# A change to a kernel

A Trainium2 kernel in raw Bass. Each change is traced through the code before it is run; then its result is given, and at the end why.

## The inputs

From the reference program:

~~~python
D_MODEL = 1024
BATCH = 1
SEQ = 1024
DEPTH = 1
GRID_W = 64
CTX_LEN = 256
HEAD_DIM = 64
W_SC = D_MODEL // 4
W_NA = D_MODEL // 2
NA_HEADS = W_NA // HEAD_DIM
W_CF = D_MODEL // 4
D_MIX = W_SC + W_NA + W_CF
SC_K = 3
CF_K = 31
NA_ROWS = 8
NA_COLS = 16
NORM_EPS = 1e-6
LN_EPS = 1e-5
PROJ_SIZES = [W_SC] * 4 + [W_NA] * 4 + [W_CF] * 3
PROJ_SPLITS = [int(s) for s in np.cumsum(PROJ_SIZES)[:-1]]
D_PROJ = int(sum(PROJ_SIZES))
_first_inputs = first_inputs
_narrow_inputs = first_inputs
A_HEADS = 4
A_HEAD_DIM = 64
A_WIDTH = A_HEADS * A_HEAD_DIM
IDX_HEADS = 4
IDX_DIM = 64
TOPK_MAX = 256
B_GROUPS = 4
B_WIDTH = 256
B_GROUP_DIM = B_WIDTH // B_GROUPS
CHUNK = 128
C_HEADS = 4
C_HEAD_DIM = 32
C_V_DIM = 2 * C_HEAD_DIM
C_WIDTH = C_HEADS * C_V_DIM
N_BRANCH = 3
D_FF = 4 * D_MODEL
Q_BLOCK = 128
EPS = 1e-6
NEG = -1e30
N_IN = sum(IN_SIZES)
_first_inputs_2 = second_inputs
_narrow_inputs_2 = second_inputs
BRANCH_WIDTH = 512
ATTN_HEADS = 8
ATTN_KV_HEADS = 2
WINDOW = 128
def setup_inputs(seed=0):
    out = dict(first_inputs(seed))
    for name, value in second_inputs(seed + 1).items():
        if name != "x":
            out[name + "_2"] = value
    for name, value in third_inputs(seed + 2).items():
        if name != "x":
            out[name + "_3"] = value
    return out
def setup_inputs(seed=0):
    import zlib
    import numpy as np
    out = dict(_drawn_inputs(seed))
    spreads = {}
    factors = {'ctx': 8.0, 'c_ctx': 8.0, 'diff_lambda_2': 26.744, 'attn_sinks_3': 6.074, 'ssd_D_3': 7.962}
    for name, (base, spread) in spreads.items():
        noise = np.random.default_rng([zlib.crc32(name.encode()), seed]).standard_normal(out[name].shape)
        drawn = base * np.exp(spread * noise) if base else spread * noise
        out[name] = __import__('jax').numpy.asarray(drawn.astype(out[name].dtype))
    for name, factor in factors.items():
        out[name] = (out[name] * factor).astype(out[name].dtype)
    return out
~~~

## The kernel

This version passes the check below. Parts that the changes do not touch are left out, as marked.

~~~python
from contextlib import ExitStack
from itertools import chain
import numpy as np
import concourse.bass as bass
from concourse import mybir
ALU = mybir.AluOpType
ACT = mybir.ActivationFunctionType
F32 = mybir.dt.float32
BF16 = mybir.dt.bfloat16
I32 = mybir.dt.int32
F32R = mybir.dt.float32r
AX = mybir.AxisListType.X
NEG = -1.0e30
D = 1024
S = 1024
NT = 8
KT = 8
class Lane:
    def __init__(self, e, sem, passed, chunks=None):
        self.e, self.sem, self.passed, self.chunks = e, sem, passed, chunks
        self.n, self.prev = 0, None
    def wait_ge(self, sem, value):
        if self.passed.get(sem.num, 0) < value:
            self.e.wait_ge(sem, value)
            self.passed[sem.num] = value
    def own(self):
        if self.prev is not None:
            self.wait_ge(*self.prev)
    def all_of(self, events):
        for sem, value in events:
            self.wait_ge(sem, value)
    def step(self):
        self.n += 1
        self.prev = (self.sem, self.n)
        return self.sem, 1
    def give(self, sig):
        sig.n += 1
        self.prev = (sig.sem, sig.n)
        return sig.sem, 1
    def fill(self, u, last=True):
        u.bank.fills += 1
        u.full = self.prev = (u.bank.s_full, u.bank.fills)
        u.bank.open = not last
        return u.bank.s_full, 1
    def free(self, u):
        self.prev = u.free
        return u.bank.s_free, 1
class ChunksOf:
    def __init__(self):
        self.closes = self.split = 0
class Signal:
    def __init__(self, sem, n):
        self.sem, self.base, self.n = sem, n, n
    def at(self, k):
        return self.sem, self.base + k
class Bank:
    def __init__(self, p, name, cols):
        self.x = p.ctx.enter_context(p.nc.psum_tensor(name, [128, cols], F32))
        self.s_full, self.s_free = p.sem(f"full_{name}"), p.sem(f"free_{name}")
        self.fills = self.uses = 0
        self.open = False
    def take(self):
        return Unit(self)
class Unit:
    def __init__(self, bank):
        bank.uses += 1
        bank.open = True
        self.bank, self.x = bank, bank.x
        self.before, self.free = (bank.s_free, bank.uses - 1), (bank.s_free, bank.uses)
        self.full = None
    def close(self):
        self.bank.open = False
class Ring:
    def __init__(self, banks):
        self.banks, self.at = list(banks), 0
    def next(self, beside=None):
        i = next(j % len(self.banks) for j in range(self.at, self.at + len(self.banks))
                 if not (self.banks[j % len(self.banks)].open or beside and beside.bank is self.banks[j % len(self.banks)]))
        self.at = (i + 1) % len(self.banks)
        return self.banks[i].take()
class Weight:
    def __init__(self, slot, buf, view, src, there, before):
        self.slot, self.buf, self.w, self.src, self.there, self.before = slot, buf, view, src, there, before
        self.done = None
class Chunk:
    def __init__(self, p, src, kt, cols, slots):
        self.src, self.kt, self.cols, self.slots = src.rearrange("(k p) c -> p k c", p=128), kt, cols, slots
        self.before = [b for i in slots for b in p.slast[i]]
        self.there = [p.expect(f"slot_{i}") for i in slots]
        use, free = p.closes + 2 * len(p.announced), max([b.closed for b in self.before])
        self.at = max(p.chunks[-1].at if p.chunks else 0, min(use, max(free + 1, use - 3)))
        p.nsplit += len(slots)
        self.count, self.done, self.closed = p.nsplit, None, None
    def size(self):
        return self.kt * self.cols // len(self.slots)
    def block(self, buf, k, c, n=128):
# ... lines 97 to 101 left out
class Stage:
    def __init__(self):
        self.U, self.K = {}, {}
class Prog:
    def __init__(self, nc, ctx, a):
        self.nc, self.ctx, self.a = nc, ctx, a
        self.sems, self.signals, self.loads = {}, {}, {}
        self.n = 0
        self.places = {}
        engines = {"T": nc.tensor, "V": nc.vector, "A": nc.scalar, "G": nc.gpsimd}
        names = {"T": "pe", "V": "dve", "A": "act", "G": "pool"}
        passed = {k: {} for k in engines}
        self.sp = Lane(nc.sync, None, {})
        chunks = {k: ChunksOf() for k in engines}
        self.lanes = [{k: Lane(e, None if k == "T" else self.sem(f"{names[k]}_{strand}"), passed[k], chunks[k])
                       for k, e in engines.items()} for strand in ("first", "second", "third")]
        self.wchunks = []
# ... lines 119 to 122 left out
    def sig(self, name):
        old = self.signals.get(name)
        self.signals[name] = Signal(self.sem(name), old.n if old else 0)
        return self.signals[name]
# ... lines 127 to 131 left out
    def sb(self, ctx, shape, dt=F32):
        self.n += 1
        place = -(-self.nc.sbuf_base // 32) * 32
        buf = ctx.enter_context(self.nc.sbuf_tensor(f"t{self.n}", shape, dt))
        self.places[buf.name] = place
        return buf
    def rounded(self, buf, shape, skip=0, dt=F32R):
        self.n += 1
        return self.nc.alloc_sbuf_tensor_at(f"t{self.n}", shape, dt, offset=self.places[buf.name] + skip)
# ... lines 141 to 145 left out
    def weight(self, src, kt, cols):
        i = self.slot()
        buf = self.wbuf[i]
        view = buf[:, :, :].rearrange("p k c -> p (k c)")[:, 0:kt * cols].rearrange("p (k c) -> p k c", k=kt)
        w = Weight(i, buf, view, src.rearrange("(k p) c -> p k c", p=128), self.expect(f"weight_{i}"), self.wlast[i])
        self.wlast[i] = w
        self.wchunks.append(w)
        return w
# ... lines 154 to 159 left out
        for L in self.lanes[0].values():
            L.chunks.closes = L.chunks.split = 0
        self.raw = self.rounded(self.wbuf[0], [128, 4, 1024], 0, F32)
        self.low, self.high = [self.rounded(self.wbuf[0], [128, 4, 1024], q) for q in (0, 16384)]
# ... lines 164 to 167 left out
        self.s_whigh, self.s_wlow = self.sig("weight_high"), self.sig("weight_low")
    def leave_slots(self):
        self.wlast = [max((self.slast[q + j][0] for j in range(2)), key=lambda c: c.closed) for q in (0, 2, 0, 2)]
        self.wat = min(0, 1, key=lambda i: self.wlast[i].closed)
# ... lines 172 to 199 left out
    def sp_weights(self, upto=None):
        while self.wloaded < (len(self.wchunks) if upto is None else upto):
            w = self.wchunks[self.wloaded]
            if w.before is not None:
                self.sp.wait_ge(*w.before.done)
            if w.src is not None:
                self.nc.sync.dma_start(w.w, w.src).then_inc(w.there[0], 16)
            self.wloaded += 1
# ... lines 208 to 210 left out
    p.wloaded, p.wat, p.wlast = 0, 0, [None] * 4
# ... lines 212 to 219 left out
    p.xt = p.sb(ctx, [128, NT, D])
    p.hT = p.sb(ctx, [128, KT, S])
# ... lines 222 to 244 left out
def mm(T, out, pairs, start=True, stop=True):
    n = len(pairs)
    for i, (a, b) in enumerate(pairs):
        ins = T.e.matmul(out, a, b, start=start and i == 0, stop=stop and i == n - 1, skip_group_check=True)
    return ins
# ... lines 250 to 258 left out
def split(x, c):
    return x.rearrange("p (h c) -> p h c", c=c)
# ... lines 261 to 276 left out
    for _ in steps:
        pass
def rest(n):
    for _ in range(n):
        yield
def pe_split_T(p, s, T, name, src, cols, ready, h=None, also=None):
# ... lines 283 to 304 left out
def pe_split_N(p, s, T, name, src, cols, ready, h=None, also=None):
# ... lines 306 to 329 left out
def act_splits(p, A):
    for c in due(p, A):
        n = c.size()
        for q, i in enumerate(c.slots):
            for b in c.before:
                A.wait_ge(*b.done)
            A.wait_ge(*c.there[q])
            A.e.activation(p.high[:, i, 0:n], p.raw[:, i, 0:n], ACT.Copy).then_inc(*A.give(p.s_whigh))
# ... lines 338 to 347 left out
def on_split_T(p, s, name, cols, L, empty, splits=None):
# ... lines 349 to 355 left out
def on_split_N(p, s, name, L, empty, splits=None):
# ... lines 357 to 377 left out
class Norm:
    def __init__(self, p, name, n, x, ready, junk, bufs, dest, g=None, last_g=None, loaded=(), wait=(), pair=False,
                 after=None, spilled=None):
        self.spilled = spilled
        self.n, self.x, self.ready, self.junk, self.bufs, self.dest = n, x, ready, junk, bufs, dest
        self.g, self.last_g, self.loaded, self.wait, self.pair = g, last_g, loaded, wait, pair
        self.after = after
        self.steps = 5 if last_g is not None else 3
        self.U, self.K = {}, {}
        of = "context" if after is not None else "norm"
        self.s_sq2, self.s_root2, self.s_scaled = [p.sig(f"{of}_{x}") for x in ("squares", "root", "scaled")]
        if last_g is not None:
            self.s_sq1, self.s_root1, self.s_x = p.sig("last_squares"), p.sig("last_root"), p.sig("last_scaled")
        if pair:
            self.s_high = p.sig("norm_high")
# ... lines 393 to 409 left out
def dve_norm(N, t, k, p, V):
# ... lines 411 to 432 left out
    if k == N.steps - 1 and N.pair:
        for h in range(2):
            u = N.U[t, h]
            high, low = [d[:, h * 4:h * 4 + 4, t, :] for d in N.dest]
# ... lines 437 to 446 left out
        a.activation(N.junk, x, ACT.Square, accum_out=p.sm[:, t:t + 1]).then_inc(*A.give(N.s_sq1))
# ... lines 448 to 454 left out
        a.activation(N.junk, x, ACT.Square, accum_out=p.sm[:, 8 + t:9 + t]).then_inc(*A.give(N.s_sq2))
# ... lines 456 to 475 left out
class Branches:
    def __init__(self, p, order, kt, cols, gate_src, weight_src, outs):
        self.order, self.kt, self.cols, self.gate_src, self.weight_src, self.outs = order, kt, cols, gate_src, weight_src, outs
        self.U = {}
        self.t_out = [p.expect(f"gate_out_{i % len(outs)}") for i in range(48)]
        self.s_high, self.s_rest, self.s_parts = p.sig("branch_high"), p.sig("first_branch_rest"), p.sig("branch_parts")
        self.pieces = [(ch, br, h, c) for ch in range(D // cols) for br in order for h in range(2)
                       for c in range(cols // 128)]
    def gate(self, g):
        return self.gate_src(self.order[g // 8], g % 8)
    def parts(self, y, low, high, ahead=1):
        self.y, self.low, self.high, self.ahead = y, low, high, ahead
# ... lines 488 to 491 left out
        self.free = [events for _, events in more] + [[self.t_out[48 - len(bufs) + q]] for q in range(len(bufs))]
        self.begin, self.first = p.ends(), len(p.chunks) - len(p.announced)
        self.t_in = [p.expect(f"gate_in_{i % len(self.bufs)}") for i in range(48)]
        self.s_gate, self.s_sum = p.sig("gate"), p.sig("branch_added")
        self.added, n = {}, 0
# ... lines 497 to 505 left out
        ch, _, h, c = self.pieces[i]
# ... lines 507 to 538 left out
def pool_first_rest(B, G, rows, n=0):
# ... lines 540 to 546 left out
        ch, br, h, c = B.pieces[i]
# ... lines 548 to 553 left out
    for i, (ch, br, h, c) in enumerate(B.pieces):
# ... lines 555 to 586 left out
    for i, (ch, br, h, c) in enumerate(B.pieces):
# ... lines 588 to 626 left out
def sp_products(p, B, SP, beside):
    n, per = len(B.bufs), 2 * B.cols // 128
    for i, (ch, br, h, c) in enumerate(B.pieces):
        j = (B.order.index(br) * 8 + ch * (B.cols // 128) + c) * 2 + h
        SP.wait_ge(*B.t_out[j])
        if i >= n:
            SP.wait_ge(*(B.s_sum.at(B.added[i - n]) if i - n in B.added else B.U[i - n].free))
# ... lines 634 to 646 left out
def pe_out(p, B, o, T, src, marks, after):
    n, first, four, all_parts = marks
    for ch in range(4):
        w = p.chunk(src[:, ch * 256:ch * 256 + 256], KT, 256)
        def rows(t, ks):
            ts = slice(t * 128, t * 128 + 128)
# ... lines 653 to 657 left out
        if ch == 0:
            T.wait_ge(*B.s_mparts.at(first))
# ... lines 660 to 663 left out
        for t in range(NT):
            ahead = ch == 0 and t < 4
# ... lines 666 to 669 left out
            rows(t, range(n if ahead else 0, KT)).then_inc(*T.fill(o.U[ch, t]))
# ... lines 671 to 679 left out
    off, at = {}, 0
# ... lines 681 to 686 left out
    at, m = p.off[name]
# ... lines 688 to 690 left out
def block1(p):
    with ExitStack() as c1:
        s = Stage()
        s.qT, s.kT = [p.sb(c1, [128, 4, S]) for _ in range(2)]
        s.vv, s.gg = [p.sb(c1, [128, NT, 512]) for _ in range(2)]
        s.aT, s.cT = [p.sb(c1, [128, 2, S]) for _ in range(2)]
        s.kcT = p.sb(c1, [128, 4, 256])
        s.vc = p.sb(c1, [128, 2, 512])
        s.modT = p.sb(c1, [128, 4, 8])
        s.ab = p.sb(c1, [128, 4, 4])
        s.t1024 = p.sb(c1, [128, 2, 1024])
# ... lines 702 to 704 left out
        s.hcT = s.aT[:, :, :].rearrange("p a b -> p (a b)").rearrange("p (k c) -> p k c", k=KT)
        s.hcp = [p.rounded(s.gg, [128, KT, 256], 4 * 512 * 4), p.rounded(s.aT, [128, KT, 256])]
        p.h = (tiled(p.rounded(p.xt, [128, KT, S])), tiled(p.rounded(p.hT, [128, KT, S])))
        with ExitStack() as c2:
# ... lines 709 to 713 left out
            s.rc = p.sb(c2, [128, 8])
            s.tb = [p.sb(c2, [128, 9, 64]) for _ in range(3)]
# ... lines 716 to 722 stand in the diff
    s.ctx_in = s.vv[:, 0:4, :].rearrange("p (t a) b -> p t (a b)", t=2)
    s.rows = s.gg[0:2, 0:4, :].rearrange("p a b -> p (a b)")
    s.t_x = [p.expect(f"x{t}") for t in range(NT)]
    s.t_ctx = [p.expect(f"y{t}") for t in range(2)]
    s.grow, s.brow = [x[0:1, :, :].rearrange("p a b -> p (a b)") for x in (s.vc, s.kcT)]
    s.gw = [x[:, q:q + 2, :].rearrange("p a b -> p (a b)").rearrange("p (k c) -> p k c", k=KT)
# ... lines 729 to 733 left out
    s.N = Norm(p, "x", NT, p.xt, lambda t: [s.t_x[t]], s.junk, bufs, p.hT)
    s.Nc = Norm(p, "ctx", 2, s.ctx_in, lambda t: [s.t_ctx[t]], s.junk, bufs, s.hcT, after=s.N)
    s.s_mod, s.s_high, s.s_low = p.sig("row_block_modulated"), p.sig("row_block_high"), p.sig("row_block_rest")
# ... lines 737 to 739 left out
    act_modulate(p, s, p.lanes[0]["A"])
    pool_modulate(p, s, p.lanes[0]["G"])
# ... lines 742 to 748 stand in the diff
    for step, n in START:
        n = int(n)
        c = n // 2 if step == "W" else n
        if step == "N":
            s.N.round(n, pe_norm, p, T)
        if step == "C":
            s.Nc.round(n, pe_norm, p, T)
        if step == "W":
# ... lines 757 to 760 left out
            T.wait_ge(*w.there)
            T.wait_ge(*s.s_silu.at(2))
            u = s.U["rows", c]
            mm(T, u.x[0:2, (n % 2) * 256:(n % 2) * 256 + 256],
# ... lines 765 to 774 stand in the diff
            T.wait_ge(*s.U["rows", c].free)
            for q in range(4):
# ... lines 777 to 782 left out
def dve_modulate(p, s, V):
# ... lines 784 to 786 left out
    for step, n in START:
# ... lines 788 to 796 left out
        if step == "M":
# ... lines 798 to 802 left out
                    *(V.free(u) if q else V.step()))
            V.own()
# ... lines 805 to 833 stand in the diff
def act_modulate(p, s, A):
    a = A.e
# ... lines 836 to 838 left out
    for step, n in START:
        c = n = int(n)
        if step == "N":
            s.N.round(n, act_norm, p, A)
        if step == "C":
# ... lines 844 to 852 stand in the diff
    for step, n in START:
        if step == "N":
            s.N.round(int(n), pool_norm, p, G)
        if step == "C":
            s.Nc.round(int(n), pool_norm, p, G)
        if step == "A":
# ... lines 859 to 864 stand in the diff
            SP.e.dma_start(p.xt[:, t, :], p.a["x"][0, t * 128:t * 128 + 128, :]).then_inc(s.t_x[t][0], 16)
    p.sp_weights(1)
    x(0, 1)
    p.sp_weights(2)
# ... lines 869 to 875 left out
    SP.e.dma_start(s.brow, p.a["b_ada"][0:1, 2 * D:3 * D]).then_inc(s.t_brow[0], 16)
    p.sp_weights()
    for n in range(4):
# ... lines 879 to 885 stand in the diff
    s.s_bias, s.s_max, s.s_free = p.sig("bias_added"), p.sig("row_max"), p.sig("gate_used")
    s.s_taps, s.s_squares, s.s_croot, s.s_cf = (p.sig("taps_done"), p.sig("conformer_squares"), p.sig("conformer_root"),
                                                p.sig("conformer_silu"))
# ... lines 889 to 896 left out
def pe_project1(p, s, T):
# ... lines 898 to 901 left out
    for ch in range(2):
        run(pe_split_T(p, s, T, f"q{ch}", win[:, 1024 + ch * 256:1280 + ch * 256], 256, s.ready))
# ... lines 904 to 909 stand in the diff
        ins.then_inc(*T.fill(u))
    def context_values(ch, w):
# ... lines 912 to 918 left out
    for ch in range(2):
        run(pe_split_T(p, s, T, f"k{ch}", win[:, 1536 + ch * 256:1792 + ch * 256], 256, s.ready,
                       also=lambda c, w: context_keys(ch, c, w)))
    for ch in range(2):
        run(pe_split_N(p, s, T, f"v{ch}", win[:, 2048 + ch * 256:2304 + ch * 256], 256, s.ready,
                       also=lambda w: context_values(ch, w)))
    for h in range(2):
# ... lines 926 to 928 left out
        mm(T, u.x[:, :], [(p.ones[:, :], half(s.cT, c, h)) for c in range(2)]).then_inc(*T.fill(u))
    def variances(w):
        for h in range(2):
# ... lines 932 to 934 left out
            mm(T, u.x[:, :], [(p.ones[:, :], half(s.t1024, c, h)) for c in range(2)]).then_inc(*T.fill(u))
# ... lines 936 to 944 left out
def conformer_taps(p, s, V):
    v, x, cT = V.e, s.t1024, s.cT
    w, bc = vec(p, "conv_cf").rearrange("p (k c) -> p k c", c=2), vec(p, "conv_cf_b")
    V.own()
    for c in range(2):
        v.tensor_scalar(cT[:, c, :], x[:, c, :], w[:, 15, c:c + 1], bc[:, c:c + 1], ALU.mult, ALU.add).then_inc(*V.step())
        t = V.prev
        for k in range(31):
# ... lines 953 to 955 left out
            lo, hi = max(0, -sh), min(S, S - sh)
# ... lines 957 to 962 left out
    for _ in range(n):
# ... lines 964 to 969 left out
        s.K[name, c, h] = V.prev
    return empty
def dve_project1(p, s, V, V2):
    v, cT = V.e, s.cT
    run(on_section_T(s, "q", 256, times_gate(s, V2, s.t1024, "q")))
    taps = conformer_taps(p, s, V2)
    for ch in range(2):
        for c in range(2):
# ... lines 978 to 980 left out
            v.tensor_scalar(half(s.qT, ch * 2 + c, 1), u.x[:, :], 0.125, None, ALU.mult).then_inc(*V.free(u))
    for ch in range(2):
# ... lines 983 to 992 left out
    for ch in range(2):
        for t in range(0, NT, 2):
# ... lines 995 to 997 left out
            v.tensor_copy(s.vv[:, t, ch * 256:ch * 256 + 256], u.x[:, 0:256]).then_inc(*V.free(u))
# ... lines 999 to 1013 left out
    for h in range(2):
# ... lines 1015 to 1018 left out
        for c in range(2):
            v.tensor_tensor(half(cT, c, h), half(cT, c, h), b, ALU.mult).then_inc(*V2.step())
# ... lines 1021 to 1029 left out
def act_project1(p, s, A, A2):
# ... lines 1031 to 1036 left out
    for ch in range(2):
        for c in range(2):
            u = s.U[f"q{ch}", c, 0]
            A.wait_ge(*u.full)
            a.activation(half(s.qT, ch * 2 + c, 0), u.x[:, :], ACT.Copy, scale=0.125).then_inc(*A.free(u))
            closed(p, A, act_splits)
            closed(p, A, act_splits)
    for ch in range(2):
# ... lines 1045 to 1051 left out
    for ch in range(2):
        for t in range(1, NT, 2):
            u = s.U[f"v{ch}", t]
            A.wait_ge(*u.full)
            a.activation(s.vv[:, t, ch * 256:ch * 256 + 256], u.x[:, 0:256], ACT.Copy).then_inc(*A.free(u))
# ... lines 1057 to 1062 left out
    for h in range(2):
        A2.wait_ge(*s.U["mean", h].free)
        for c in range(2):
            a.activation(half(x, c, h), half(s.cT, c, h), ACT.Square).then_inc(*(A2.give(s.s_squares) if c else A2.step()))
    def gates(ch, tiles):
        for t in tiles:
            u = s.U[f"g{ch}", t]
            A.wait_ge(*u.full)
            a.activation(s.gg[:, t, ch * 256:ch * 256 + 256], u.x[:, 0:256], ACT.Silu).then_inc(*A.free(u))
# ... lines 1072 to 1095 left out
def sp_bias1(p, s, SP, n):
# ... lines 1097 to 1099 left out
    lo, hi = window_of(j)
# ... lines 1101 to 1103 left out
    SP.e.dma_start(s.tb[n % 3][:, 0:hi - lo, :], p.a["tb"][:, h, slot:slot + hi - lo, :]).then_inc(s.t_tb[n][0], 16)
def window_of(j):
    return min(max(2 * j - 4, 0), 8), min(max(2 * j - 3, 0), 8) + 8
def mix1(p, s):
# ... lines 1108 to 1118 stand in the diff
    nw = 64 * (hi - lo)
    us, qs = [], []
# ... lines 1121 to 1131 left out
    for i in range(2):
        mm(T, us[i].x[:, nw:nw + 256], [(qs[i], s.kcT[64 * i:64 * i + 64, ht, :])]).then_inc(*T.fill(us[i]))
def pe_attention1(p, s, T):
    s.pv = {}
    for ch in range(2):
# ... lines 1137 to 1143 left out
    for n in range(64):
        j, h = n // 8, n % 8
        lo, hi = window_of(j)
        nw = 64 * (hi - lo)
        P, PT = s.pb[n % 2], s.pt[n % 2]
# ... lines 1149 to 1163 left out
        cols = slice(h * 64, h * 64 + 64)
        pairs = [(PT[:, b, :], s.vv[:, lo // 2 + b, cols]) for b in range(4)]
# ... lines 1166 to 1173 left out
        mm(T, po.x[:, cols], pairs).then_inc(*T.fill(po, h == 7))
# ... lines 1175 to 1179 left out
def dve_scores1(p, s, V, n):
    v = V.e
    j, h = n // 8, n % 8
    lo, hi = window_of(j)
# ... lines 1184 to 1195 left out
def dve_attention1(p, s, V):
    v = V.e
    for n in range(64):
# ... lines 1199 to 1210 left out
        if h == 7:
# ... lines 1212 to 1216 left out
            if j:
                V.wait_ge(*s.U["o_turn", j - 1].full)
# ... lines 1219 to 1223 left out
            v.tensor_tensor(s.osb[:, :], s.osb[:, :], s.gg[:, j, :], ALU.mult).then_inc(*V.give(s.s_osb))
        if h == 0 and j % 2:
            u = s.U["o_turn", j - 1]
            V.wait_ge(*u.full)
            v.tensor_copy(s.qT[:, :, j * 128 - 128:j * 128], split(u.x[:, :], 128)).then_inc(*V.free(u))
        yield
def act_scores1(p, s, A, n):
    j, h = n // 8, n % 8
    lo, hi = window_of(j)
# ... lines 1233 to 1239 left out
def act_attention1(p, s, A):
    a = A.e
    def out_turned(j):
        u = s.U["o_turn", j]
        A.wait_ge(*u.full)
        a.activation(s.qT[:, :, j * 128:j * 128 + 128], split(u.x[:, :], 128), ACT.Copy).then_inc(*A.free(u))
    for n in range(64):
        j, h = n // 8, n % 8
        lo, hi = window_of(j)
# ... lines 1249 to 1252 left out
        if hi - lo > 8:
            a.activation(PT[0:64, 6, :], u.x[0:64, 256:384], ACT.Copy).then_inc(*A.step())
        a.activation(PT[:, 4:6, :], split(u.x[:, 0:256], 128), ACT.Copy).then_inc(*A.free(u))
        yield
# ... lines 1257 to 1262 stand in the diff
            out_turned(j - 1)
        yield
    out_turned(7)
def sp_attention1(p, s, SP):
    for n in range(3, 5):
        sp_bias1(p, s, SP, n)
    for n in range(64):
        yield
        if n % 2 and n + 1 < 64:
            sp_bias1(p, s, SP, n + 4)
# ... lines 1273 to 1278 stand in the diff
        yield from rest(2 * KT - 1)
        p.sp_chunks(p.nloaded + 1)
# ... lines 1281 to 1291 left out
def dve_branches1(p, s, V):
    v, aT = V.e, s.aT
# ... lines 1294 to 1310 left out
    def b_times(c, h, u):
        V.wait_ge(*u.full)
        V.wait_ge(*s.s_conv.at(2))
        v.tensor_tensor(half(aT, c, h), half(aT, c, h), u.x[:, :], ALU.mult).then_inc(*V.free(u))
# ... lines 1315 to 1319 left out
def act_branches1(p, s, A):
    for chunk in range(2):
        def first(c, h, u):
# ... lines 1323 to 1325 left out
        yield from on_split_T(p, s, f"h{chunk}", 128, A, first, act_splits)
        yield from on_split_T(p, s, f"c{chunk}", 128, A, nothing, act_splits)
    yield from on_split_T(p, s, "b", 256, A, nothing, act_splits)
    yield from on_split_T(p, s, "sg", 256, A, gate1(s, A, ACT.Silu, lambda c, h: [s.K["sg", 0, h] if c else s.s_conv.at(2)]),
# ... lines 1330 to 1357 stand in the diff
                                k == 0, k == len(o.pairs) - 1)
                ins.then_inc(*T.fill(u))
            if ch == 3:
                after(t)
    for w in o.ahead:
        w.done = T.prev
def dve_add_out(p, o, V, after):
# ... lines 1365 to 1382 stand in the diff
            for ch in chs:
                if ch == 0:
                    if t + 2 < NT:
                        tile(t + 2)
                    if t == 3:
                        weight(1)
                elif ch == 1 and t < 2:
                    weight(2 + t)
# ... lines 1391 to 1408 stand in the diff
def act_add_out(p, o, A, after, beside=None):
    a = A.e
    def weight(ch):
        A.wait_ge(*o.ahead[ch].there)
        if ch >= 2:
            A.wait_ge(*o.U[0, NT - 1].full)
# ... lines 1415 to 1427 stand in the diff
            weight(1)
    if beside:
        beside()
    weight(2)
    weight(3)
    for t in range(NT):
        after(t)
def out1(p, s, c2):
    s.tmp = [p.sb(c2, [128, 256])[:, :] for _ in range(2)]
    w0 = p.sb(c2, [128, KT, 256], F32R)
    s.gate, s.t_gate = p.sb(c2, [128, D]), p.expect("z2")
    s.fg, s.g2, b0, b1 = [s.kT[:, q, :] for q in range(4)]
# ... lines 1440 to 1448 stand in the diff
             spilled=t_spill)
    lane = p.lanes[0]
    ki = p.ki = Keys(p, s)
    pe_add_out(p, o, lane["T"], lambda t: N.round(t, pe_norm, p, lane["T"]))
    N.finish(pe_norm, p, lane["T"], beside=lambda i: pe_keys(p, ki, N, 0, range(2 * i, 2 * i + 2), lane["T"]))
    pe_keys_turned(p, ki, 0, lane["T"])
    pe_keys(p, ki, N, 1, range(KT), lane["T"])
    p.use_slots()
    for src, kt, cols in first2(p):
        p.announce(src, kt, cols)
    dve_add_out(p, o, lane["V"], lambda t: N.round(t, dve_norm, p, lane["V"]))
# ... lines 1460 to 1467 stand in the diff
    N.finish(pool_norm, p, lane["G"])
    pool_splits(p, lane["G"])
    sp_out1(p, s, ki, N, t_x, t_spill, p.sp)
    return [N.U[NT - 1, 1].free]
class Keys:
    def __init__(self, p, s):
        self.raw = p.rounded(s.t512b, [128, KT, 68], 0, F32)
        self.high, self.low = p.rounded(s.vc, [128, KT, 68]), p.rounded(s.kcT, [128, KT, 68])
        self.there, self.s_high, self.s_low = p.expect("y0"), p.sig("key_weights_high"), p.sig("key_weights_rest")
        self.rows, self.s_rows = s.t1024[0:68, 1, :], p.sig("key_rows")
        self.u, self.tiles = p.s.next(), p.s.next()
        self.half = []
        self.full = []
# ... lines 1481 to 1502 left out
def act_keys(ki, A):
    A.wait_ge(*ki.there)
    A.e.activation(ki.high[:, :, :], ki.raw[:, :, :], ACT.Copy).then_inc(*A.give(ki.s_high))
def pool_keys(ki, G):
    G.wait_ge(*ki.s_high.at(1))
# ... lines 1508 to 1523 stand in the diff
        SP.wait_ge(*N.s_x.at(t + 1))
        SP.e.dma_start(p.xd[t * 128:t * 128 + 128, :], p.xt[:, t, :]).then_inc(t_spill[t][0], 16)
# ... lines 1526 to 1546 left out
    s.th, s.begin = th, p.ends()
# ... lines 1548 to 1554 left out
    p.xt, p.hT = p.hT, p.xt
# ... lines 1556 to 1601 left out
def finish_branches2(p, s):
# ... lines 1603 to 1607 left out
    s.t_x = [p.expect(f"x{t}") for t in range(NT)]
    pe_products(p, B, one["T"])
    for ch in range(2):
# ... lines 1611 to 1614 left out
    def own_x(i):
        if i == 3:
            p.sp.all_of(B.begin)
        if i >= 16 and i % 4 == 0:
            t = i // 4 - 4
            p.sp.e.dma_start(p.hT[:, t, :], p.xd[t * 128:t * 128 + 128, :]).then_inc(s.t_x[t][0], 16)
# ... lines 1621 to 1637 left out
def pe_times_values(p, s, T, key, po, out, values, last):
    g, n = 0, len(s.parts[key])
    for j, (i, m, u) in enumerate(s.parts[key]):
        T.wait_ge(*u.free)
        PT = s.pt[i % len(s.pt)]
# ... lines 1643 to 1854 left out
    q.least, q.span, q.count, q.sign, q.T, q.need = [small[:, a:a + 6] for a in range(0, 36, 6)]
# ... lines 1856 to 1941 left out
        T, need, (tie, rank) = q.T[:, c:c + 1], q.need[:, c:c + 1], [b[:, 0:nk] for b in q.ties[x]]
# ... lines 1943 to 2220 left out
    G.e.affine_select(out=s.wsT[:, :, :], in_=s.wsT[:, :, :], compare_op=ALU.is_ge, fill=0.0, base=0,
                      pattern=[[0, 4], [1, 128]], channel_multiplier=-1).then_inc(*G.give(s.s_ws))
# ... lines 2223 to 2286 left out
    for dst, src, t in ((s.wsT[:, :, :], a["sgu_wT"].rearrange("g s t -> s g t"), s.t_c[0]),
                        (s.dl[:, :], a["diff_lambda_2"][0].rearrange("a b -> (a b)").partition_broadcast(128), s.t_c[1]),
                        (s.sg_g[:, :], a["sgu_norm_g_2"][0].partition_broadcast(128), s.t_c[2]),
                        (s.sg_b[:, :], a["sgu_norm_b_2"][0].partition_broadcast(128), s.t_c[3]),
                        (s.gsub[:, :], a["diff_subln_g_2"][0].partition_broadcast(128), s.t_c[4]),
                        (s.bs, a["sgu_bT"], s.t_c[5])):
# ... lines 2293 to 2366 left out
def pool_out2(p, s, N, begin, G):
# ... lines 2368 to 2371 left out
    for t in range(NT):
        N.round(t, pool_norm, p, G)
        if t in (4, 5):
            hi, lo = mlp_part(s, t - 4)
# ... lines 2376 to 2390 left out
def pe_first_up(p, s, N, T, c, rows):
    wh, wl = mlp_part(s, c)
# ... lines 2393 to 2407 left out
def mlp_part(s, j):
    kt = s.chunks[j // 2][1]
    hi, lo = s.parts[3 if j == 63 else j % 3]
    return split(hi, 1024 // kt), split(lo, 1024 // kt)
def pe_mlp(p, s, T):
    T.all_of(s.begin)
    for f in range(8):
        for c, h in ups(f):
            j = f * 8 + c
            if ("up", f, c, h) not in s.U:
                wh, wl = mlp_part(s, j)
# ... lines 2419 to 2438 left out
def pe_down(p, s, T, f, t, c, rows):
    j, ts = f * 8 + 4 + c, slice(t * 128, t * 128 + 128)
    wh, wl = mlp_part(s, j)
# ... lines 2442 to 2452 left out
class Early:
    def __init__(self, p, name):
        (src, kt, cols) = first3(p)[0]
        self.name, self.u, self.w = name, p.s.next(), p.chunk(src, kt, cols)
# ... lines 2457 to 2471 left out
def dve_mlp(p, s, V):
    v = V.e
    V.all_of(s.begin)
    def splits(j):
        for i in mlp_splits(j):
            w, kt = s.chunks[i // 2]
            hi, lo = mlp_part(s, i)
# ... lines 2479 to 2484 left out
    for f in range(8):
# ... lines 2486 to 2493 left out
        for cs in ((0, 1, 2, 3),) if f == 7 else ((0,), (1,), (2,), (3,)):
# ... lines 2495 to 2498 left out
            for t in range(NT):
                for c in cs:
                    u, xs = s.U["down", f, c, t], p.xt[:, t, c * 256:c * 256 + 256]
# ... lines 2502 to 2565 left out
    def __init__(self, place):
        self.place, self.at = place, 0
# ... lines 2568 to 3821 left out
~~~

## The check

Each version is built for the chip and then run in the instruction-level simulator with its race detector on. The run must end, and the outputs must be finite and agree with the reference within bounds. A version can fail by a data race, a semaphore race, a deadlock, NaN or inf, wrong values, a read of memory that it has not written, or a refusal by the build. The simulator fills memory that was never written with NaN and refuses most reads of bytes that still belong to an earlier tile.

## Change 1, to the kernel above

~~~diff
--- before.py
+++ after.py
@@ -716,7 +716,6 @@
             modulate(p, s)
             project1(p, s)
             mix1(p, s)
-        p.leave_slots()
         with ExitStack() as c2:
             return out1(p, s, c2)
 def modulate(p, s):
@@ -742,7 +741,7 @@
     sp_modulate(p, s, p.sp)
 ADA = (0, 4, 1, 5, 2, 6, 3, 7)
 START = [s.split(".") for s in ("W.0 N.0 N.1 W.1 R.0 N.2 N.3 W.2 M.0 N.4 N.5 W.3 R.1 N.6 N.7 W.4 M.1 N.8 N.9 C.0 W.5 R.2 "
-                                "C.1 C.2 W.6 M.2 C.3 A.0 W.7 R.3 A.1 S.0 G.0 M.3 A.2 A.3 G.1 G.2 G.3").split()]
+                                "C.1 C.2 W.6 M.2 C.3 A.0 W.7 R.3 A.1 S.0 G.0 M.3 A.2 A.3 G.1 G.2 G.3 X.0").split()]
 def pe_modulate(p, s, T):
     T.wait_ge(*p.t_const)
     cs2 = s.cs[:, :].rearrange("p (w k) -> p k w", w=2)
@@ -765,10 +764,13 @@
                [(cs2[:, k, :], w.w[:, k, :]) for k in range(KT)]).then_inc(*T.fill(u, n % 2 == 1))
             w.done = u.full
         if step == "G":
-            u = s.U["gate", n] = p.g.next()
-            T.wait_ge(*u.before)
+            if n == 0:
+                s.U["gate"] = p.s.next()
+                T.wait_ge(*s.U["gate"].before)
+            u = s.U["gate"]
             T.wait_ge(*s.t_gw[n])
-            mm(T, u.x[0:2, 0:256], [(cs2[:, k, :], s.gw[n][:, k, :]) for k in range(KT)]).then_inc(*T.fill(u))
+            mm(T, u.x[0:2, n * 256:n * 256 + 256], [(cs2[:, k, :], s.gw[n][:, k, :]) for k in range(KT)]
+               ).then_inc(*T.fill(u, n == 3))
         if step == "M":
             u = s.U["mod", c] = p.g.next()
             T.wait_ge(*u.before)
@@ -805,29 +807,32 @@
             gv = vec(p, "norm_g")[:, 2 * c:2 * c + 2].unsqueeze(2).broadcast_to([128, 2, 2])
             v.scalar_tensor_tensor(split(s.ab[:, c, :], 2), split(m[:, 4:8], 2), 1.0, gv, ALU.add, ALU.mult
                                    ).then_inc(*V.step())
-        if step == "G":
-            u, cols = s.U["gate", n], slice(n * 256, n * 256 + 256)
+        if step == "G" and n == 3:
+            u = s.U["gate"]
             V.wait_ge(*u.full)
             V.wait_ge(*s.t_brow)
-            v.tensor_tensor(s.grow[:, cols], u.x[0:1, 0:256], s.brow[:, cols], ALU.add).then_inc(*V.free(u))
-            s.K["grow", n] = V.prev
+            v.tensor_tensor(s.grow, u.x[0:1, :], s.brow, ALU.add).then_inc(*V.free(u))
+            s.K["grow"] = V.prev
         if step == "A":
             V.own()
-            for N in (s.N, s.Nc):
-                for h in range(2):
-                    V.wait_ge(*N.U[N.n - 1, h].free)
+            for h in range(2):
+                V.wait_ge(*s.N.U[NT - 1, h].free)
             for q in range(2):
-                k = 2 * c + q
-                for w, x in ((0, p.hT), (1, s.hcT)):
-                    v.tensor_scalar(x[:, k, :], x[:, k, :], s.ab[:, c, 2 * q + w:2 * q + w + 1],
-                                    m_of(s, c, q, w), ALU.mult, ALU.add).then_inc(*V.give(s.s_mod))
+                modulate_rows(s, V, p.hT, 2 * c + q, 0)
             low_parts(p, s, V, 2 * c)
-def m_of(s, c, q, w):
-    return s.modT[:, c, 2 * q + w:2 * q + w + 1]
+        if step == "X":
+            for h in range(2):
+                V.wait_ge(*s.Nc.U[1, h].free)
+            for k in range(KT):
+                modulate_rows(s, V, s.hcT, k, 1)
+def modulate_rows(s, V, x, k, w):
+    c, q = k // 2, 2 * (k % 2) + w
+    V.e.tensor_scalar(x[:, k, :], x[:, k, :], s.ab[:, c, q:q + 1], s.modT[:, c, q:q + 1], ALU.mult, ALU.add
+                      ).then_inc(*V.give(s.s_mod))
 def low_parts(p, s, L, k):
-    L.wait_ge(*s.s_high.at(2 * k + 2))
-    for (hi, lo), x in ((both_parts(p), p.hT), (s.hcp, s.hcT)):
-        L.e.tensor_tensor(lo[:, k, :], x[:, k, :], hi[:, k, :].bitcast(F32), ALU.subtract).then_inc(*L.step())
+    hi, lo = both_parts(p)
+    L.wait_ge(*s.s_high.at(k + 1))
+    L.e.tensor_tensor(lo[:, k, :], p.hT[:, k, :], hi[:, k, :].bitcast(F32), ALU.subtract).then_inc(*L.step())
     s.ready[k].append(L.prev)
 def both_parts(p):
     return [x.rearrange("p k t c -> p k (t c)") for x in p.h]
@@ -844,9 +849,12 @@
             s.Nc.round(n, act_norm, p, A)
         if step == "A":
             for k in (2 * c, 2 * c + 1):
-                A.wait_ge(*s.s_mod.at(2 * k + 2))
-                for (hi, _), x in ((both_parts(p), p.hT), (s.hcp, s.hcT)):
-                    a.activation(hi[:, k, :], x[:, k, :], ACT.Copy).then_inc(*A.give(s.s_high))
+                A.wait_ge(*s.s_mod.at(k + 1))
+                a.activation(both_parts(p)[0][:, k, :], p.hT[:, k, :], ACT.Copy).then_inc(*A.give(s.s_high))
+        if step == "X":
+            for k in range(KT):
+                A.wait_ge(*s.s_mod.at(KT + k + 1))
+                a.activation(s.hcp[0][:, k, :], s.hcT[:, k, :], ACT.Copy).then_inc(*A.give(s.s_high))
         if step == "S":
             act_splits(p, A)
 def pool_modulate(p, s, G):
@@ -859,6 +867,12 @@
             low_parts(p, s, G, 2 * int(n) + 1)
         if step == "S":
             pool_splits(p, G)
+        if step == "X":
+            for k in range(KT):
+                G.wait_ge(*s.s_high.at(KT + k + 1))
+                G.e.tensor_tensor(s.hcp[1][:, k, :], s.hcT[:, k, :], s.hcp[0][:, k, :].bitcast(F32), ALU.subtract
+                                  ).then_inc(*G.step())
+            s.context_ready = G.prev
 def sp_modulate(p, s, SP):
     def x(*ts):
         for t in ts:
@@ -879,7 +893,7 @@
         src = p.a["w_ada"][0, :, 2 * D + n * 256:2 * D + n * 256 + 256].rearrange("(k p) c -> p k c", p=128)
         SP.e.dma_start(s.gw[n], src).then_inc(s.t_gw[n][0], 16)
     p.sp_chunks()
-    SP.wait_ge(*s.K["grow", 3])
+    SP.wait_ge(*s.K["grow"])
     SP.e.dma_start(p.gr, s.grow).then_inc(s.t_grow[0], 16)
 def project1(p, s):
     s.t_tb = [p.expect(f"bias{n % 3}") for n in range(64)]
@@ -904,6 +918,7 @@
     def context_keys(ch, c, w):
         u = s.U["kc", ch, c] = p.g.next()
         T.wait_ge(*u.before)
+        T.wait_ge(*s.context_ready)
         for k in range(KT):
             ins = three(T, u.x[:, 0:256], (w.block(p.high, k, 0), w.block(p.low, k, 0)), [x[:, k, :] for x in s.hcp],
                         k == 0, k == KT - 1)
@@ -1108,11 +1123,14 @@
     s.s_osb, s.s_conv = p.sig("attention_out"), p.sig("short_conv_done")
     first, second = p.lanes[0], p.lanes[1]
     run(both(pe_attention1(p, s, first["T"]), pe_branches1(p, s, second["T"]), BESIDE))
+    s.last = s.U["cg", 1, 1]
+    out_begins(p, s)
     run(both(dve_attention1(p, s, first["V"]), dve_branches1(p, s, second["V"]), BESIDE))
     run(both(act_attention1(p, s, first["A"]), act_branches1(p, s, second["A"]), BESIDE))
     pool_branches1(p, second["G"])
+    pool_out_begins(p, s, second["G"])
     run(both(sp_attention1(p, s, p.sp), sp_branches1(p), BESIDE))
-BESIDE = 0.83
+BESIDE = 0.92
 def pe_scores1(p, s, T, n):
     j, ht = n // 8, n % 8 // 2
     lo, hi = window_of(j)
@@ -1257,6 +1275,10 @@
         if n % 2 and n + 1 < 64:
             act_scores1(p, s, A, n + 1)
             act_scores1(p, s, A, n + 2)
+        if n == 59:
+            act_out_weight(s, A)
+        if n == 62:
+            act_out_tiles(s, A)
         if n + 2 < 64:
             yield
         if h == 0 and j and j % 2 == 0:
@@ -1273,6 +1295,8 @@
             sp_bias1(p, s, SP, n + 5)
         if n + 2 < 64:
             yield
+        if n == 57:
+            p.sp_weights(p.wloaded + 1)
         yield
 def sp_branches1(p):
     for chunk in range(10):
@@ -1330,28 +1354,58 @@
                           act_splits)
     yield from on_split_T(p, s, "cg", 256, A, gate1(s, A, ACT.Silu, lambda c, h: [s.K["cg", 0, h] if c else s.K["sg", 1, h]]),
                           act_splits)
+def out_begins(p, s):
+    p.leave_slots()
+    s.w_first = p.weight(p.a["w_out"][0][:, 0:256], KT, 256)
+    s.w_parts = p.rounded(s.t1024, [128, KT, 256]), p.rounded(s.w_first.buf, [128, KT, 256])
+    high = p.rounded(p.hT, [128, KT, S])
+    s.out_parts = [(x, hi, p.rounded(x, x.shape)) for x, hi in ((s.aT, high[:, 0:2, :]), (s.qT, high[:, 2:6, :]),
+                                                               (s.cT, high[:, 6:8, :]))]
+    s.s_w1high, s.s_w1, s.s_t1high, s.s_t1 = [p.sig(f"out_first_{x}") for x in ("weight_high", "weight_rest", "tiles_high",
+                                                                              "tiles_rest")]
+def act_out_weight(s, A):
+    A.wait_ge(*s.w_first.there)
+    A.e.activation(s.w_parts[0][:, :, :], s.w_first.w, ACT.Copy).then_inc(*A.give(s.s_w1high))
+def act_out_tiles(s, A):
+    A.wait_ge(*s.last.full)
+    A.wait_ge(*s.K["sg", 1, 1])
+    A.wait_ge(*s.K["cg", 1, 1])
+    for t in range(2):
+        A.wait_ge(*s.U["o_turn", t].free)
+        ts = slice(t * 128, t * 128 + 128)
+        for x, hi, lo in s.out_parts:
+            A.e.activation(hi[:, :, ts], x[:, :, ts], ACT.Copy).then_inc(*A.give(s.s_t1high))
+def pool_out_begins(p, s, G):
+    g = G.e
+    G.wait_ge(*s.s_w1high.at(1))
+    g.tensor_tensor(s.w_parts[1][:, :, :], s.w_first.w, s.w_parts[0][:, :, :].bitcast(F32), ALU.subtract
+                    ).then_inc(*G.give(s.s_w1))
+    for t in range(2):
+        ts = slice(t * 128, t * 128 + 128)
+        for n, (x, hi, lo) in enumerate(s.out_parts):
+            G.wait_ge(*s.s_t1high.at(3 * t + n + 1))
+            g.tensor_tensor(lo[:, :, ts], x[:, :, ts], hi[:, :, ts].bitcast(F32), ALU.subtract).then_inc(*G.give(s.s_t1))
 class AddOut:
-    def __init__(self, p, operands, wh, src, begin, t_x, gate=None):
-        self.src, self.begin, self.t_x, self.gate = src, begin, t_x, gate
-        self.operands = [(m, p.rounded(m, m.shape), hi) for m, hi in operands]
-        self.pairs = [(hi[:, k, :], lo[:, k, :]) for m, lo, hi in self.operands for k in range(m.shape[1])]
-        self.ahead = [p.weight(src[:, ch * 256:ch * 256 + 256], KT, 256) for ch in range(4)]
+    def __init__(self, p, s, wh, src, t_x, gate):
+        self.src, self.begin, self.t_x, self.gate, self.first = src, s.begin, t_x, gate, s
+        self.operands = s.out_parts
+        self.pairs = [(hi[:, k, :], lo[:, k, :]) for m, hi, lo in self.operands for k in range(m.shape[1])]
+        self.ahead = [s.w_first] + [p.weight(src[:, ch * 256:ch * 256 + 256], KT, 256) for ch in range(1, 4)]
         self.lows = [p.rounded(w.buf, [128, KT, 256]) for w in self.ahead]
-        self.highs = [*wh, wh[0], p.rounded(self.ahead[0].buf, [128, KT, 256])]
+        self.highs = [s.w_parts[0], *wh, p.rounded(self.ahead[0].buf, [128, KT, 256])]
         self.U, self.K = {}, {}
         self.s_whigh, self.s_w = p.sig("out_weight_high"), p.sig("out_weight_parts")
         self.s_thigh, self.s_tile = p.sig("out_tile_high"), p.sig("out_tile_parts")
 PASSES = ((0,), (1,), (2, 3))
 def pe_add_out(p, o, T, after):
-    T.all_of(o.begin)
     for chs in PASSES:
         for t in range(NT):
             ts = slice(t * 128, t * 128 + 128)
             for ch in chs:
                 u = o.U[ch, t] = p.g.next()
                 T.wait_ge(*u.before)
-                T.wait_ge(*o.s_w.at(ch + 1))
-                T.wait_ge(*o.s_tile.at(t + 1))
+                T.wait_ge(*(o.s_w.at(ch) if ch else o.first.s_w1.at(1)))
+                T.wait_ge(*(o.s_tile.at(t - 1) if t > 1 else o.first.s_t1.at(3 * t + 3)))
                 h, l = o.highs[ch], o.lows[ch]
                 for k, (hi, lo) in enumerate(o.pairs):
                     ins = three(T, u.x[:, 0:256], (hi[:, ts], lo[:, ts]), (h[:, k, :], l[:, k, :]),
@@ -1365,18 +1419,15 @@
     v = V.e
     def weight(ch):
         h, l = o.highs[ch][:, :, :], o.lows[ch][:, :, :]
-        V.wait_ge(*o.s_whigh.at(ch + 1))
+        V.wait_ge(*o.s_whigh.at(ch))
         v.tensor_tensor(l, o.ahead[ch].w, h.bitcast(F32), ALU.subtract).then_inc(*V.give(o.s_w))
     def tile(t):
         ts = slice(t * 128, t * 128 + 128)
-        V.wait_ge(*o.s_thigh.at(t + 1))
-        for n, (m, lo, hi) in enumerate(o.operands):
+        V.wait_ge(*o.s_thigh.at(t - 1))
+        for n, (m, hi, lo) in enumerate(o.operands):
             v.tensor_tensor(lo[:, :, ts], m[:, :, ts], hi[:, :, ts].bitcast(F32), ALU.subtract
                             ).then_inc(*(V.give(o.s_tile) if n == len(o.operands) - 1 else V.step()))
     V.all_of(o.begin)
-    weight(0)
-    tile(0)
-    tile(1)
     added = [None, None]
     for chs in PASSES:
         for t in range(NT):
@@ -1391,18 +1442,14 @@
                 u, xs = o.U[ch, t], p.xt[:, t, ch * 256:ch * 256 + 256]
                 V.wait_ge(*u.full)
                 V.wait_ge(*o.t_x[t])
-                if o.gate is None:
-                    v.tensor_tensor(xs, xs, u.x[:, 0:256], ALU.add).then_inc(*V.free(u))
-                else:
-                    b = o.gate[1][(t + ch) % 2]
-                    V.wait_ge(*o.gate[2])
-                    if added[(t + ch) % 2]:
-                        V.wait_ge(*added[(t + ch) % 2])
-                    v.tensor_tensor(b, u.x[:, 0:256], o.gate[0][:, ch * 256:ch * 256 + 256],
-                                    ALU.mult).then_inc(*V.free(u))
-                    V.own()
-                    v.tensor_tensor(xs, xs, b, ALU.add).then_inc(*V.step())
-                    added[(t + ch) % 2] = V.prev
+                b = o.gate[1][(t + ch) % 2]
+                V.wait_ge(*o.gate[2])
+                if added[(t + ch) % 2]:
+                    V.wait_ge(*added[(t + ch) % 2])
+                v.tensor_tensor(b, u.x[:, 0:256], o.gate[0][:, ch * 256:ch * 256 + 256], ALU.mult).then_inc(*V.free(u))
+                V.own()
+                v.tensor_tensor(xs, xs, b, ALU.add).then_inc(*V.step())
+                added[(t + ch) % 2] = V.prev
             if ch == 3:
                 o.K["x", t] = V.prev
                 after(t)
@@ -1415,13 +1462,10 @@
         a.activation(o.highs[ch][:, :, :], o.ahead[ch].w, ACT.Copy).then_inc(*A.give(o.s_whigh))
     def tile(t):
         ts = slice(t * 128, t * 128 + 128)
-        for n, (m, lo, hi) in enumerate(o.operands):
+        for n, (m, hi, lo) in enumerate(o.operands):
             a.activation(hi[:, :, ts], m[:, :, ts], ACT.Copy
                          ).then_inc(*(A.give(o.s_thigh) if n == len(o.operands) - 1 else A.step()))
     A.all_of(o.begin)
-    weight(0)
-    tile(0)
-    tile(1)
     for t in range(2, NT):
         tile(t)
         if t == 5:
@@ -1440,9 +1484,7 @@
     s.begin = p.ends()
     s.t_g = [p.expect("z0"), p.expect("z1")]
     t_x = [p.expect(f"x{t}") for t in range(NT)]
-    high = [p.rounded(s.gg, [128, 2, S]), p.rounded(s.vv, [128, 4, S]), p.rounded(s.gg, [128, 2, S], 8 * S)]
-    o = AddOut(p, list(zip((s.aT, s.qT, s.cT), high)), (w0, p.rounded(p.hT, [128, KT, 256])), p.a["w_out"][0],
-               s.begin, t_x, (s.gate, s.tmp, s.t_gate))
+    o = AddOut(p, s, (p.rounded(s.vv, [128, KT, 256]), w0), p.a["w_out"][0], t_x, (s.gate, s.tmp, s.t_gate))
     t_spill = [p.expect(f"x{t}") for t in range(NT)]
     p.h = (tiled(p.rounded(p.hT, [128, KT, S])), p.rounded(p.xt, [128, NT, KT, 128]).rearrange("p t k c -> p k t c"))
     N = Norm(p, "x", NT, p.xt, lambda t: [o.K["x", t]], s.t1024[:, 0, :], [b0, b1], p.h, s.g2, s.fg, s.t_g, pair=True,
@@ -1460,8 +1502,8 @@
     N.finish(dve_norm, p, lane["V"])
     act_add_out(p, o, lane["A"], lambda t: N.round(t, act_norm, p, lane["A"]), lambda: act_keys(ki, lane["A"]))
     N.finish(act_norm, p, lane["A"], beside=lambda i: act_keys_out(ki, 0, lane["A"]) if i == 3 else None)
+    act_splits(p, lane["A"])
     act_keys_out(ki, 1, lane["A"])
-    act_splits(p, lane["A"])
     pool_keys(ki, lane["G"])
     for t in range(NT):
         N.round(t, pool_norm, p, lane["G"])
@@ -1508,16 +1550,17 @@
     G.e.tensor_tensor(ki.low[:, :, :], ki.raw[:, :, :], ki.high[:, :, :].bitcast(F32), ALU.subtract
                       ).then_inc(*G.give(ki.s_low))
 def sp_out1(p, s, ki, N, t_x, t_spill, SP):
+    SP.wait_ge(*s.last.full)
+    for t in range(NT):
+        SP.e.dma_start(p.xt[:, t, :], p.a["x"][0, t * 128:t * 128 + 128, :]).then_inc(t_x[t][0], 16)
     SP.all_of(s.begin)
-    p.sp_weights()
     SP.wait_ge(*s.t_grow)
     SP.e.dma_start(s.gate[:, :], p.gr[0].partition_broadcast(128)).then_inc(s.t_gate[0], 16)
+    p.sp_weights()
     SP.e.dma_start(ki.raw[:, :, :], p.a["w_in_2"][0][:, 1024:1092].rearrange("(k p) c -> p k c", p=128)
                    ).then_inc(ki.there[0], 16)
     SP.e.dma_start(s.fg, p.a["final_g"].partition_broadcast(128)).then_inc(s.t_g[0][0], 16)
     SP.e.dma_start(s.g2, p.a["attn_norm_g_2"][0].partition_broadcast(128)).then_inc(s.t_g[1][0], 16)
-    for t in range(NT):
-        SP.e.dma_start(p.xt[:, t, :], p.a["x"][0, t * 128:t * 128 + 128, :]).then_inc(t_x[t][0], 16)
     for t in range(NT):
         if t == NT - 1:
             p.sp_chunks()
~~~

### Trace

1. Hunks in order.
- `block1`: `p.leave_slots()` moves into `out_begins`.
- `START` gains `X.0`.
- `pe_modulate` G: one `p.s` unit, four 256-column groups.
- `dve_modulate`: one gate add at n == 3. `hT` is modulated in A and `hcT` in X, with `s_mod` renumbered.
- `low_parts`: `hT` only, `s_high.at(k + 1)`.
- Act and Pool get X steps on `hcp`. Pool sets `context_ready`.
- SP waits `K["grow"]`. `context_keys` waits `context_ready`.
- `mix1`: `out_begins`, `pool_out_begins`, `BESIDE` 0.92. Act adds at n == 59 and 62, SP at n == 57.
- `AddOut`: first weight and tiles 0 and 1 come prepared. High parts lie in `hT`, first high weight in `t1024`.
- PE, DVE and Act add-out: counts shift, PE loses `T.all_of(o.begin)`.
- `act_splits` precedes `act_keys_out(ki, 1)`.
- `sp_out1`: x loads come before `begin`, weights after the gate row.

2. Does the gate unit fit? The highest slice is 768:1024. Scores on the `us` units reach `nw + 256` = 576 + 256 = 832 columns, so such a unit is wider than one 512-column bank; the ring's constructor is left out. Groups n = 0, 1 fall in one 2 KiB bank and n = 2, 3 in the next. The Trainium skill's PSUM page says `first_mm` clears bits and not data. Group 0 is finished when group 1 starts, so its values stay. `T.fill(u, n == 3)` keeps the unit open and adds four increments; `u.full` ends at the fourth, which DVE awaits. DVE frees once. `grow` is a row of `vc`, 2*512 = 1024, and `brow` of `kcT`, 4*256 = 1024: the shapes match if the unit has 1024 columns.

3. Modulation counts. DVE gives `s_mod` for k = 0..7 in A.0..A.3, then 9..16 in X. Act waits `at(k + 1)` in A (1 first, 8 last) and `at(KT + k + 1)` in X (9, middle 13, last 16). `s_high` runs the same way, and Pool waits 9..16 in X. In A.0 DVE modulates k = 0, 1, then waits high 1 and writes low 0; Pool waits high 2. No wait precedes its producer.

4. Are `ab` and `modT` complete at X? M.3 stands before A.2, whose `V.own()` waits for the last `ab` write. X comes after A.3. The dropped Nc waits return in X as `s.Nc.U[1, h].free`, before `hcT` is touched.

5. Can PE see an unfinished context? `hcp[1]` lies over `hcT` in `aT` with the same [128, 8, 256] layout, so Pool's subtraction is elementwise in place. `hcp[0]` begins 8192 bytes into `gg`, beyond the rows held in the first 8192. Pool's eighth X step is `context_ready`, and `T.wait_ge(*s.context_ready)` stands before the matmuls. Context values follow on the same queue. The q chunks need only `s.ready[k]`, each a low part that follows its high part.

6. Does X form a cycle? Act X waits DVE X, which follows gate n = 3, which waits PE G.3 and the `brow` DMA. PE reaches G.3 without needing X. None.

7. `out_begins`. It is traced after PE's mix, so `closed` and `U["cg", 1, 1]` should exist. `leave_slots` sees the slots after all chunks taken by PE. Weight 0's `before` is a chunk whose `done` is a PE event, and SP waits on it in `sp_weights(p.wloaded + 1)` at n == 57. The DMA therefore replaces raw/low slots after PE used them.

8. Does that SP wait block bias loads? At n = 57 the loads for 61 and 62 are already issued; 63 comes at n = 59. The chosen weight slot is the one with the older last chunk. PE finishes branches near 0.92*64 = 59 trips, and the older chunk earlier, so it does not depend on bias 63. `both` is left out; this rests on the fraction meaning what its use suggests.

9. Act at n == 59 writes `t1024` (8*256*4 = 8192 bytes, exactly its 2*1024*4) after only `w_first.there`. Who still reads `t1024`? Project1 passes it as the destination of `times_gate`, while `gate1(s, A, ...)` has no buffer argument. The gate scratch is thus apparently another buffer, since the product could not otherwise keep both. The short convolution may read `t1024`; its body is left out. Act's own sg gate waits `s.s_conv.at(2)` before n = 59 under 0.92, which orders a convolution read. The decisive body is unseen, so this stays the weakest spot.

10. Act at n == 62 writes `hT` columns 0:256. `hT` holds the low part of h, read by PE projections. `A.wait_ge(*s.last.full)` follows the final projection unit. Waits on `K["sg", 1, 1]` and `K["cg", 1, 1]` cover final `aT` and `cT`; `o_turn` 0 and 1 frees cover `qT`. Does Act wait for itself? Its cg Silu must precede the wait. Branches end near trip 59, before 62, and DVE's product needs only that. 0.92 leaves a few trips.

11. Pool's in-place lows. It waits `s_w1high.at(1)`, then `s_t1high.at(1..6)`. Columns 0:256 of `qT` hold turned outputs; scores at j = 7 read columns 896:1024. So no reader remains. All operands are SBUF, legal for GpSimd.

12. PE without `begin`. ch 0: `s_w1.at(1)`; t = 0 waits `s_t1.at(3)`, t = 1 `at(6)`, t = 2 `s_tile.at(1)`, t = 7 `at(6)`. DVE runs tile 2..7 = six gives. ch 1..3 wait `s_w.at(1..3)`, three gives. Act's `s_thigh` and `s_whigh` match `at(t - 1)` and `at(ch)`. PSUM reuse is held by `u.before`.

13. Norm writes its high part to `hT`, where add-out's highs now live. Both use the [128, 8, 1024] layout. Norm tile t writes columns t*128:t*128+128 after `o.K["x", t]`, which follows PE's ch 3 on tile t, the last reader of those columns. Tile t + 1's columns are separate. Its junk, `t1024[:, 0, :]`, overlays the ch 0 high weight, last read in pass 0. Both are ordered.

14. Weight highs. ch 1 in `vv` is written after Act's `begin`; ch 2 in `w0` and ch 3 over weight 0's buffer both wait `o.U[0, NT - 1].full`. No overlap with a live reader.

15. SP x loads. `xt` holds h's high part, read by PE only until `s.last.full`; SP waits that. DVE adds wait `o.t_x[t]`. The gate row, in reused memory, still follows `SP.all_of(s.begin)`.

16. `act_splits` before `act_keys_out(ki, 1)`: `p.sp_chunks()` at t == NT - 1 waits weights' `done`, PE events before the keys. The first due chunks do not appear to need the second key rows. SP's later lines are left out.

17. Weighing. No printed line yields a fault. The riskiest new access is Act's write of `t1024` at n == 59, ordered by Act's earlier `s.s_conv.at(2)` wait; next is the `hT` reuse, closed by `o.K["x", t]`. The forecast is a pass, with a data race on `t1024` as the leading alternative.

Verdict before the run: it passes the check (chance of passing: 76 in 100).

### Result

The version read memory that it had not written, or went out of bounds.

~~~text
RuntimeError: Attempt to read data for sbuf tensor t55_5723 (id: 60) accessed memory that's potentially conflicting with
  - t45_4437 (line 140, 
~~~

## Trying a fix

The message says a read through t55 met bytes belonging to t45, a tensor made at line 140 by `rounded`; the rest is cut. Counting back, `lows[0]` as t55 makes `p.rounded(s.vv, ...)` t54, `s.gate` t53, `w0` t52, `s.tmp` t50 and t51, the three low tiles t47 to t49, `high` t46, and `s.w_parts[1]` t45. The change has Pool write the first low weight through `s.w_parts[1]`, while `self.lows` makes another tensor over `w_first.buf`, which PE reads in pass 0. A semaphore orders the bytes but does not make them t55's. The repair must read through the tensor written, so entry 0 becomes `s.w_parts[1]`. `highs[0]` and `out_parts` already share theirs; later low weights are written and read through one tensor.

~~~diff
--- before.py
+++ after.py
@@ -1392,5 +1392,5 @@
         self.pairs = [(hi[:, k, :], lo[:, k, :]) for m, hi, lo in self.operands for k in range(m.shape[1])]
         self.ahead = [s.w_first] + [p.weight(src[:, ch * 256:ch * 256 + 256], KT, 256) for ch in range(1, 4)]
-        self.lows = [p.rounded(w.buf, [128, KT, 256]) for w in self.ahead]
+        self.lows = [s.w_parts[1]] + [p.rounded(w.buf, [128, KT, 256]) for w in self.ahead[1:]]
         self.highs = [s.w_parts[0], *wh, p.rounded(self.ahead[0].buf, [128, KT, 256])]
         self.U, self.K = {}, {}
~~~

Pool and PE now name one tensor for the first low weight, at the same address and shape, so the refused read goes. Indices 1 to 3 keep their buffers, no count moves and no space is added. `highs[3]` still overwrites that buffer only after pass 0. What remains is a fault that the stop hid: the later reuse of `t1024` and `hT`, or the moved `act_splits`. The printed waits order these, so a pass is likely. Chance of passing: 86 in 100.

The patched version passed the check.

The run confirms that PE's read of the first low weight was the refused one and that no further fault the check detects lay behind it; the patched version was not run on a chip. The patch only quiets the check: address, shape, dtype and every wait stay as they were, and nothing of the change is given up. The tensor count assumes that the left-out lines between allocate nothing.

## Why change 1 failed

The deciding rule comes from the message and the check's text: most reads through a tensor, this matmul's among them, are refused while its bytes still belong to an earlier one, whatever semaphore orders the write before the read. By the code, a chip would read the right bytes; only the checker objects. In the kernel before the change, `weight(0)` on DVE wrote through `o.lows[ch]` itself, the tensor that PE read.

The trace in hindsight. The counts in step 12 hold, but the step left a gap. It closed the first pass with "ch 0: `s_w1.at(1)`" and did not ask whether the semaphore's producer wrote through the tensor that PE reads. Step 14 listed the weight highs and ended "No overlap with a live reader" without visiting `self.lows`. Step 1 did not mention it either. Step 17's "No printed line yields a fault" was false for the same reason.

The printed code showed the gap. `self.highs` was changed to take `s.w_parts[0]` and `self.operands` to take `s.out_parts`, but `self.lows` still called `p.rounded` for every entry of `self.ahead`. At the same time `weight(0)` was removed from `dve_add_out`, the only writer through `o.lows[0]`.

Step 9 inferred from argument lists that the gate scratch is apparently not `t1024`; the bodies are left out, so that was not established. The leading alternative that step 17 named, a race on `t1024`, is not in the result. The patched version keeps that same write in `act_out_weight` and passes.

To carry over. When a change moves or replaces a write of a buffer, check that each later read goes through the tensor by which those bytes were last written, or a view of it, not through another alias from `p.rounded` over the same bytes; matching addresses and semaphore counts do not satisfy this checker.
